# A change to a kernel

A Trainium2 kernel in Tile. Each change is traced through the code before it is run; then its result is given, and at the end why.

## The inputs

From the reference program:

~~~python
D_MODEL = 2048
BATCH = 1
SEQ = 512
DEPTH = 1
CHUNK = 64
N_META = 16
Q_BLOCK = 128
N_BRANCH = 2
BRANCH_WIDTH = D_MODEL // 2
HD_A = 128
H_A = BRANCH_WIDTH // HD_A
KV_A = H_A // 2
ROT_A = HD_A // 4
H_IDX = D_MODEL // 128
D_IDX = 64
ROT_IDX = D_IDX // 4
TOPK_MAX = 256
DK_B = 128
H_B = BRANCH_WIDTH // DK_B
DV_B = BRANCH_WIDTH // H_B
ROPE_THETA = 500000.0
EPS = 1e-6
SPLIT_SIZES = (H_A * HD_A, KV_A * HD_A, KV_A * HD_A, BRANCH_WIDTH,
               H_IDX * D_IDX, D_IDX, H_IDX,
               H_B * DK_B, H_B * DK_B, H_B * DV_B, BRANCH_WIDTH,
               N_BRANCH * D_MODEL)
N_IN = sum(SPLIT_SIZES)
kernel_name = "hybrid_dsa_hgrn2_gated_merge"
_drawn_inputs = setup_inputs
def setup_inputs(seed: int = 0) -> dict:
    key = jax.random.key(seed)
    ks = jax.random.split(key, 12)
    f32 = jnp.float32
    D = D_MODEL
    return {
        "x": jax.random.normal(ks[0], (BATCH, SEQ, D), f32),
        "meta_tokens": jax.random.normal(ks[1], (N_META, D), f32),
        "hgrn_lb_logits": 0.1 * jax.random.normal(ks[2], (DEPTH + 1, H_B * DK_B), f32),
        "norm_g": 1.0 + 0.02 * jax.random.normal(ks[3], (DEPTH, D), f32),
        "w_in": jax.random.normal(ks[4], (DEPTH, D, N_IN), f32) * D ** -0.5,
        "q_norm_g": 1.0 + 0.02 * jax.random.normal(ks[5], (DEPTH, HD_A), f32),
        "k_norm_g": 1.0 + 0.02 * jax.random.normal(ks[6], (DEPTH, HD_A), f32),
        "idx_k_norm_g": 1.0 + 0.02 * jax.random.normal(ks[7], (DEPTH, D_IDX), f32),
        "hgrn_out_norm_g": 1.0 + 0.02 * jax.random.normal(ks[8], (DEPTH, DV_B), f32),
        "w_branch": jax.random.normal(ks[9], (DEPTH, N_BRANCH, BRANCH_WIDTH, D), f32) * BRANCH_WIDTH ** -0.5,
        "w_out": jax.random.normal(ks[10], (DEPTH, D, D), f32) * D ** -0.5,
    }
def setup_inputs(seed=0):
    import zlib
    import numpy as np
    out = dict(_drawn_inputs(seed))
    spreads = {}
    factors = {'meta_tokens': 2.792,
     'hgrn_lb_logits': 8.0,
     'norm_g': 5.187,
     'q_norm_g': 8.0,
     'k_norm_g': 8.0,
     'idx_k_norm_g': 8.0,
     'hgrn_out_norm_g': 8.0}
    for name, (base, spread) in spreads.items():
        noise = np.random.default_rng([zlib.crc32(name.encode()), seed]).standard_normal(out[name].shape)
        drawn = base * np.exp(spread * noise) if base else spread * noise
        out[name] = __import__('jax').numpy.asarray(drawn.astype(out[name].dtype))
    for name, factor in factors.items():
        out[name] = (out[name] * factor).astype(out[name].dtype)
    return out
~~~

## The kernel

This version passes the check below. Parts that the changes do not touch are left out, as marked.

~~~python
from contextlib import ExitStack
import numpy as np
import concourse.bass as bass
import concourse.tile as tile
from concourse import mybir
from concourse._compat import with_exitstack
F32 = mybir.dt.float32
F32R = mybir.dt.float32r
BF16 = mybir.dt.bfloat16
U8 = mybir.dt.uint8
AF = mybir.ActivationFunctionType
OP = mybir.AluOpType
AX = mybir.AxisListType.X
D = 2048
NT = 512
NM = 16
T = NT + NM
KT = D // 128
EPS = 1e-6
TOPK = 128
NEG = -3.4e38
BIAS = -1e30
C_QA, C_KA, C_VA, C_ZA, C_QI, C_KI, C_QB, C_FB, C_IB, C_ZB, C_G = (
    0, 1024, 1536, 2048, 3072, 4096, 4176, 5200, 6224, 7248, 8272)
N_IN = 12368
LEVELS = (1, 2, 4, 8, 16, 32, 64)
KQ = (144, 272, 400, 528)
WAIT = object()
FIRST = ((0, 2), ("m", 2), (0, 1), ("m", 1), (1, 3), (0, 1), ("m", 1), (1, 1))
NEXT = {(0, 0): (1,), (0, 2): (0, "m", 1), (0, 5): (0, "m", 1), (0, 6): (2,), (0, 7): (2,), (0, 8): (3,),
        (0, 9): (2, 3), (0, 10): (2, 3), (0, 11): (3,), (0, 13): (3,), (0, 15): (2, 3), (1, 2): (2, 3),
        (1, 6): (2,)}
SPLITS = {(0, 3): 2, (0, 4): 3, (1, 9): 4, (1, 12): 5}
LAT = 180.0
ROOM = 2
SAME = {"pe": 0.0, "act": 60.0, "dve": 125.0, "pool": 60.0}
MARGIN = 300.0
NSLOT = 69
NZ = 4
class Core:
    def __init__(self, nc):
        self.nc = nc
        self.clk = {"pe": 0.0, "act": 0.0, "dve": 0.0, "pool": 0.0}
        self.wr = {}
        self.ac = {}
    def at(self, eng, cost, outs, ins):
        t = self.clk[eng]
        for a in ins:
# ... lines 49 to 66 left out
    def n(ap):
        r = 1
        for s in ap.shape[1:]:
            r *= s
        return r
    def mm(self, out, lhsT, rhs, start, stop, loose=False):
        n = self.n(rhs)
        if rhs.dtype == F32R:
            c = max(108.0, n * 0.4167 + 2.7)
        else:
            c = max(1.63 * lhsT.shape[1], n * 1.667)
        if loose:
            self.nc.tensor.matmul(out, lhsT, rhs, start=start, stop=stop, skip_group_check=True)
        else:
            self.nc.tensor.matmul(out, lhsT, rhs, start=start, stop=stop)
        return self.at("pe", c, [out], [lhsT, rhs])
    def tr(self, out, in_, ident):
        self.nc.tensor.transpose(out, in_, ident)
        return self.at("pe", 107.0, [out], [in_])
    def act(self, out, in_, f, **kw):
        self.nc.scalar.activation(out, in_, f, **kw)
        outs = [out] + ([kw["accum_out"]] if "accum_out" in kw else [])
        ins = [in_] + [v for v in kw.values() if not isinstance(v, (int, float)) and v is not kw.get("accum_out")]
        return self.at("act", 60 + 0.833 * self.n(in_), outs, ins)
    def tt(self, out, a, b, op):
        self.nc.vector.tensor_tensor(out, a, b, op=op)
        return self.at("dve", 65 + 1.042 * self.n(out), [out], [a, b])
    def ptt(self, out, a, b, op):
        self.nc.gpsimd.tensor_tensor(out, a, b, op=op)
        c = 160 * self.n(out) + 300 if op == OP.pow else 120 + 2.2 * self.n(out)
        return self.at("pool", c, [out], [a, b])
    def dma_add(self, out, a):
        self.nc.gpsimd.dma_start(out, a, accum_op=OP.add)
        return self.at("pool", 4000.0, [out], [out, a])
    def ts(self, out, a, s1, s2, op0, op1=None):
        if op1 is None:
            self.nc.vector.tensor_scalar(out, a, s1, None, op0=op0)
        else:
            self.nc.vector.tensor_scalar(out, a, s1, s2, op0=op0, op1=op1)
        ins = [a] + [s for s in (s1, s2) if s is not None and not isinstance(s, (int, float))]
        return self.at("dve", 65 + 0.53 * self.n(out), [out], ins)
    def stt(self, out, a, s, b, op0, op1):
        self.nc.vector.scalar_tensor_tensor(out, a, s, b, op0=op0, op1=op1)
        ins = [a, b] + ([] if isinstance(s, (int, float)) else [s])
        return self.at("dve", 80 + 1.042 * self.n(out), [out], ins)
    def red(self, out, a, op=OP.add):
        self.nc.vector.tensor_reduce(out, a, axis=AX, op=op)
        return self.at("dve", 65 + 1.042 * self.n(a), [out], [a])
    def dve(self, outs, ins, n, f):
        f(self.nc.vector)
        return self.at("dve", 75 + 1.042 * n, outs, ins)
    def pool(self, outs, ins, n, f):
        f(self.nc.gpsimd)
        return self.at("pool", 100 + 2 * n, outs, ins)
class Slots:
    def __init__(self, core, pool, tags, shape, space):
        self.core, self.pool, self.shape = core, pool, shape
        self.free = list(tags)
        self.last = {t: (0.0, "pe") for t in tags}
        self.tag = {}
        self.k = 0
        self.peak = 0
        self.total = len(tags)
    def get(self, name, dt=F32):
        assert self.free, "out of " + name
        t = min(self.free, key=lambda x: self.last[x][0])
        self.free.remove(t)
        self.peak = max(self.peak, self.total - len(self.free))
        self.k += 1
        a = self.pool.tile(self.shape, dt, name=f"{name}_{self.k}", tag=t)
        nm = a.tensor.name
        self.tag[nm] = t
        self.core.ac[nm] = self.last[t]
        return a
    def put(self, *aps):
        for a in aps:
            nm = a.tensor.name
            t = self.tag.pop(nm)
            self.last[t] = self.core.ac.get(nm, (0.0, "pe"))
            self.free.append(t)
    def add(self, tags):
        self.free += tags
        self.total += len(tags)
        for t in tags:
            self.last[t] = (self.core.clk["pe"], "pe")
@with_exitstack
def hybrid_kernel(ctx, tc, x, meta, vecs, w_in, rows, w_branch, w_out,
# ... lines 154 to 156 left out
    cp = ctx.enter_context(tc.tile_pool(name="consts", bufs=1))
    wp = ctx.enter_context(tc.tile_pool(name="weights", bufs=1))
    sp = ctx.enter_context(tc.tile_pool(name="slots", bufs=1))
    pp = ctx.enter_context(tc.tile_pool(name="psum", bufs=1, space=bass.MemoryType.PSUM))
    E = Core(nc)
    S = Slots(E, sp, [f"s{i}" for i in range(NSLOT)], [128, T], None)
# ... lines 163 to 166 left out
        def __init__(self, gen, prio):
            self.gen, self.prio, self.t, self.done = gen, prio, 0.0, False
        def step(self):
            try:
                r = next(self.gen)
            except StopIteration:
                self.done = True
                tasks.remove(self)
                return True
            if r is WAIT:
                return False
            self.t = r or 0.0
            return True
    def spawn(gen, prio=1):
        t = Task(gen, prio)
        i = len(tasks)
        while i and tasks[i - 1].prio > prio:
            i -= 1
        tasks.insert(i, t)
        return t
    def pump(limit=3000.0):
        moved = True
        while moved:
            moved = False
            for t in list(tasks):
                now = E.clk["pe"]
                lim = limit if t.prio < 5 else 1200.0
                if t.t + MARGIN <= now and E.clk["dve"] < now + lim and E.clk["act"] < now + limit:
                    if not t.done and t.step():
                        moved = True
                        break
    def finish(t):
        while not t.done:
            pump(1e9)
            if t.done:
                break
            nxt = [u for u in tasks if u.t > E.clk["pe"]]
            if nxt:
                E.clk["pe"] = max(E.clk["pe"], min(u.t for u in nxt))
            else:
                assert any(u.step() for u in list(tasks)), "stuck"
    need = [2]
    def bank(name):
        while len(B1.free) <= need[0]:
            yield WAIT
        return B1.get(name)
    def pair(name, keep=0):
        while len(B2.free) <= keep:
            yield WAIT
        return B2.get(name)
    def slots(name, n=1, dt=F32):
        return [S.get(name, dt) for _ in range(n)]
    def slot(name, dt=F32):
        return S.get(name, dt)
    X = {}
    blocks = [("m", NM, 0)] + [(b, 128, NM + 128 * b) for b in range(4)]
    def load_x(b, q):
        X[b] = slots("x", 4)
        for c in range(4):
            q.dma_start(X[b][c][:, :512], x[0, 128 * b:128 * b + 128, 512 * c:512 * c + 512])
    mhalf = cp.tile([128, 8], F32, name="mhalf")
    E.dve([mhalf], [], 8, lambda v: v.memset(mhalf, -0.5))
    warm = cp.tile([128, 1], F32, name="warm")
    E.act(warm, mhalf[:, 0:1], AF.Square)
    load_x(0, nc.sync)
    ident = cp.tile([128, 128], F32, name="ident")
# ... lines 233 to 237 left out
    for c in range(2):
        s = wp.tile([128, 1024], F32, name=f"xm{c}", tag=f"wh{c}")
# ... lines 240 to 244 left out
    RB = tabs[0][:, 320:512]
    tabI = tabs[1][:, 0:160].rearrange("p (b d) -> p b d", b=5)
    wi = tabs[1][:, 160:224].rearrange("p (b d) -> p b d", b=4)
    masks = cp.tile([128, 7 * 256 + 512], U8, name="masks")
    def load_consts():
        nc.sync.dma_start(RB, rows.to_broadcast([128, 192]))
        nc.sync.dma_start(tabI, tab_i)
        nc.sync.dma_start(CQ[:, :512], tab_q[:, :512])
        nc.sync.dma_start(SQ[:, :512], tab_q[:, 512:])
        nc.sync.dma_start(tabA, tab_a)
    def make_masks():
        mf = slot("mf")
        nc.sync.dma_start(mf[:, :448], masks_d)
        yield E.clk["pe"] + 3000.0
        for i in range(7):
            yield E.dve([masks], [mf], 256, lambda v: v.tensor_copy(
                masks[:, 256 * i:256 * i + 256].rearrange("p (c n) -> p c n", c=4),
                mf[:, None, 64 * i:64 * i + 64].to_broadcast([128, 4, 64])))
        yield E.dve([masks], [ident], 512, lambda v: v.tensor_copy(
            masks[:, 1792:2304].rearrange("p (c n) -> p c n", c=4), ident[:, None, :].to_broadcast([128, 4, 128])))
        S.put(mf)
    w_in2 = w_in[0]
# ... lines 267 to 269 left out
        def __init__(self, kind, c0, nc_, meta=False, mv=None, kts=KT, done=None, req=None, n=0, pre=None):
            self.kind, self.c0, self.ncols, self.meta, self.kts = kind, c0, nc_, meta, kts
            self.done, self.req, self.n, self.pre = done, req, n, pre
            self.mv = mv
            step = 8
            self.chunks = []
            for k0 in range(0, kts, step):
                ch = {"job": self, "k0": k0, "nk": step, "c0": c0, "ncols": nc_, "i": len(stream)}
                stream.append(ch)
                self.chunks.append(ch)
                ch["prep"] = len(preps_)
                preps_.append(ch)
# ... lines 282 to 297 left out
    NRAW = 6
    NWS = 3
    def load_chunk(ch):
        j, i = ch["job"], ch["i"]
        r = wp.tile([128, 1024], F32, name=f"raw{i}", tag=f"raw{i % NRAW}")
        nk, k0, c0, nc_ = ch["nk"], ch["k0"], ch["c0"], ch["ncols"]
        src = {"br": w_branch[0, j.n], "out": w_out[0]}.get(j.kind, w_in2)
        v = r[:, :nk * nc_].rearrange("p (k n) -> p k n", k=nk)
        s = src[128 * k0:128 * (k0 + nk), c0:c0 + nc_].rearrange("(k p) n -> p k n", p=128)
        nc.sync.dma_start(v, s)
        ch["raw"] = r
    def load_upto(i):
        while state["dma"] <= min(i, len(stream) - 1):
            load_chunk(stream[state["dma"]])
            state["dma"] += 1
    def split_upto(i):
        while state["split"] <= min(i, len(preps_) - 1):
            k = state["split"]
            ch = preps_[k]
            if "pair" in ch:
                prep_op(k, ch)
            else:
                split_chunk(k, ch)
            state["split"] += 1
    def hi_lo(k, src, m):
        h = wp.tile([128, 1024], F32R, name=f"wh{k}", tag=f"wh{k % NWS}")
        l = wp.tile([128, 1024], F32R, name=f"wl{k}", tag=f"wl{k % NWS}")
        E.act(h[:, :m], src, AF.Copy)
        (E.ptt if k < 6 else E.tt)(l[:, :m], src, h[:, :m].bitcast(F32), OP.subtract)
        return h, l
# ... lines 328 to 346 left out
    def sum_1(pr):
        if not hasattr(pr, "s1"):
            load_upto(pr.raw["22"]["i"])
            pr.s1 = wp.tile([128, 1024], F32, name=f"sum1_{pr.raw['11']['i']}", tag="s1")
            E.tt(pr.s1, pr.raw["21"]["raw"], pr.raw["22"]["raw"], OP.add)
    def sum_2(pr):
        if not hasattr(pr, "s2"):
            pr.s2 = wp.tile([128, 1024], F32, name=f"sum2_{pr.raw['11']['i']}", tag="s2")
            E.tt(pr.s2, pr.s1, pr.raw["11"]["raw"], OP.add)
    def sum_3(pr):
        if not hasattr(pr, "s3"):
            pr.s3 = pr.raw["21"]["raw"]
            E.dma_add(pr.s3, pr.raw["11"]["raw"])
    def sum_4(pr):
        if not hasattr(pr, "s4"):
            pr.s4 = pr.raw["12"]["raw"]
            E.dma_add(pr.s4, pr.s2)
# ... lines 364 to 381 left out
    cvec = cp.tile([128, 35], F32, name="cvec")
    MT = cp.tile([128, 256], F32, name="MT")
    lbt = cp.tile([128, 8, 4], F32, name="lbt")
    gq1 = cp.tile([128, 2], F32, name="gq1")
    tabQ = cp.tile([128, 4, 64], F32, name="tabQ")
    tabK = cp.tile([128, 5, 64], F32, name="tabK")
    def consts():
# ... lines 389 to 394 left out
        E.tt(lbt[:, :, 3], lbt[:, :, 1], lbt[:, :, 2], OP.add)
        E.dve([lbt], [lbt], 8, lambda v: v.reciprocal(lbt[:, :, 3], lbt[:, :, 3]))
        E.tt(lbt[:, :, 0], lbt[:, :, 1], lbt[:, :, 3], OP.mult)
        yield E.ts(lbt[:, :, 1], lbt[:, :, 0], -1.0, 1.0, OP.mult, OP.add)
        E.dve([gq1], [cvec], 2, lambda v: v.tensor_copy(gq1, cvec[:, 32:34]))
        E.dve([gq1], [], 2, lambda v: v.memset(gq1[0:32, :], 1.0))
        for t, o, nb in ((tabQ, 64, 4), (tabK, 128, 5)):
            E.tt(t[:, :, 0:32], tabA[:, :nb, 0:32], RB[:, None, o:o + 32].to_broadcast([128, nb, 32]), OP.mult)
# ... lines 403 to 405 left out
    st = {b: cp.tile([128, 8], F32, name=f"st{b}") for b, _, _ in blocks}
    junk = slots("junk", 2)
    def norm_x(b):
        p = NM if b == "m" else 128
        for c in range(4):
            xs, ac = X[b][c][:p, :512], st[b][:p, c:c + 1]
            if c % 2:
                E.dve([junk[c % 2], st[b]], [xs], 512, lambda v: v.scalar_tensor_tensor(
                    junk[c % 2][:p, :512], xs, 1.0, xs, op0=OP.mult, op1=OP.mult, accum_out=ac))
            else:
# ... lines 416 to 427 left out
    def halves(a):
        return a[:, :528].rearrange("p (a b) -> p a b", a=2)
    def tok(b):
        o = 128 * b + (8 if b < 2 else 16)
        return slice(o, o + 128)
# ... lines 433 to 437 left out
        pb = B1.get("px")
# ... lines 439 to 474 left out
    CQ, SQ = slot("cq"), slot("sq")
    def ki_task(kw):
        pb = yield from pair("pki")
# ... lines 478 to 514 left out
        pb = yield from pair("pki")
# ... lines 516 to 529 left out
    def idx_task(j, xq):
        a, b = slot("qpx"), slot("qxc")
        n = 512
        mask = [(i + 8 if i < 8 else (i - 8 if i < 16 else i)) for i in range(32)]
        E.dve([a], [xq], n, lambda v: v.stream_shuffle(a[:, :n], xq[:, :n], mask))
        E.tt(b[:, :n], xq[:, :n], CQ[:, :n], OP.mult)
        E.tt(a[:, :n], a[:, :n], SQ[:, :n], OP.mult)
# ... lines 537 to 550 left out
        for i in range(2):
            hd = 2 * j + i
            for qt in range(4):
                kq = KQ[qt]
                lq = st_[i][:, 128 * qt:128 * qt + 128]
                if kq > 512:
                    pb = yield from pair("psc")
                    for c in range(2):
                        E.mm(pb[:, c, :264], lq, kkH[:, 264 * c:264 * c + 264], True, False)
                        e = E.mm(pb[:, c, :264], lq, kkL[:, 264 * c:264 * c + 264], False, True)
                    v = pb[:, :, :264]
                else:
                    pb = yield from bank("psc")
                    E.mm(pb[:, :kq], lq, kkH[:, :kq], True, False)
                    e = E.mm(pb[:, :kq], lq, kkL[:, :kq], False, True)
                    v = pb[:, :kq]
                yield e
# ... lines 568 to 585 left out
    def topk_done():
        return len(topk_tasks) == 4 and all(t.done for t in topk_tasks)
    bias = [cp.tile([128, k], BF16, name=f"bias{k}") for k in KQ]
    def topk_task(qt):
# ... lines 590 to 592 left out
        sc = score[qt][:, :kq]
        E.dve([sc], [], 64, lambda v: v.memset(sc[0:64, kq - 64:kq], NEG))
        ws = slot("tk")
        w = ws[:, :kq]
        m8 = cp.tile([128, 8], F32, name=f"m8_{qt}")
        src = sc
        for r in range(TOPK // 8):
            E.dve([m8], [src], kq, lambda v: v.max(m8, src))
            e = E.dve([w], [src, m8], kq, lambda v: v.match_replace(w, m8, src, NEG))
            src = w
            yield e
# ... lines 604 to 609 left out
    KM, VX = MT[:, 0:64], MT[:, 64:128]
    vxd = tc.dram_tile([128, 64], F32, name="vxd")
    stored = set()
    def dram(name, w):
        return tc.dram_tile([128, w], F32, name=name)
# ... lines 615 to 618 left out
    def room(n, keep=4):
        while len(S.free) < n + keep:
            yield WAIT
    def keep_out(moves, tiles, e, key):
        yield e
        for dst, src in moves:
            nc.sync.dma_start(dst, src if src.dtype == F32 else src.bitcast(F32))
        S.put(*tiles)
        stored.add(key)
    def back_T(y, p, pbv):
        for b in range(4):
            e = E.tr(pbv[:, p * b:p * b + p], y[:p, 128 * b:128 * b + 128], ident[:p, :p])
        return e
    def split_T(dst, pbv, gcol, dl, c0, n):
        E.act(dst[:, c0:c0 + n], pbv, AF.Copy, scale=gq1[:, gcol:gcol + 1])
        return E.stt(dl[:, c0:c0 + n], pbv, gq1[:, gcol:gcol + 1], dst[:, c0:c0 + n].bitcast(F32),
                     OP.mult, OP.subtract)
    def ka_task(g, xk):
        yield from room(2)
        pb = yield from bank("pka")
# ... lines 639 to 646 left out
        pb = yield from bank("pka")
# ... lines 648 to 677 left out
        pb = yield from bank("pva")
# ... lines 679 to 708 left out
        e = E.tt(vS[64:80, :512], pm[:16], vS[0:16, :512].bitcast(F32), OP.subtract)
        B1.put(pm)
        yield e
    zad = [tc.dram_tile([128, 512], F32, name=f"zad{h}") for h in range(8)]
    yd = [tc.dram_tile([128, 512], F32, name=f"yd{h}") for h in range(8)]
    def spill(dst, s, e, key=None):
        yield e
        nc.sync.dma_start(dst, s[:, :512])
        S.put(s)
        if key:
            y_out.add(key)
    y_out = set()
    small = [cp.tile([128, 16], F32, name=f"small{i}") for i in range(2)]
    SC = 128.0 ** -0.5
    def q_task(h, xq):
        yield from room(2)
        pb = yield from bank("pqa")
        for b in range(4):
            e = E.tr(pb[:, 128 * b:128 * b + 128], xq[:, 128 * b:128 * b + 128], ident)
        S.put(xq)
        yield e
        y, e = yield from norm_rope(pb.rearrange("p (b d) -> p b d", b=4), 128, 4, tabQ, "qa")
        B1.put(pb)
        yield e
        yield from room(2)
        pb = yield from bank("pqa")
        e = back_T(y, 128, pb)
        yield e
        qH, qL = slot("qH", F32R), slot("qL", F32R)
        e = split_T(qH, pb, 0, qL, 0, 512)
        S.put(y)
        B1.put(pb)
        spawn(keep_out([(qd_[h][0], qH[:, :512]), (qd_[h][1], qL[:, :512])], (qH, qL), e, ("q", h)), 0)
    att = {}
    def att_task(h):
        g = h // 2
        while not vx3 or h and att.get(h - 1, 0) < 1 or not topk_done():
            yield WAIT
        yield from room(2 if g in kTH else 6, 6)
        if g not in kTH:
            for d, src, n in ((kTH, kd_[g][0], T), (kTL, kd_[g][1], T), (vH, vd_[g][0], 512), (vL, vd_[g][1], 512)):
                d[g] = slot("kv", F32R)
                nc.sync.dma_start(d[g][:, :n].bitcast(F32), src)
        qH, qL = slot("qH", F32R), slot("qL", F32R)
        for i, t in enumerate((qH, qL)):
            nc.sync.dma_start(t[:, :512].bitcast(F32), qd_[h][i])
        yield E.clk["pe"] + 7000.0
        while h and att[h - 1] < 2 or len(S.free) < 8:
            yield WAIT
        sm = small[h % 2]
        ps, pbs, vs = {}, {}, {}
        for qt in (3, 2, 1, 0):
            kq = KQ[qt]
            sl = slice(128 * qt, 128 * qt + 128)
            if kq > 512:
                pb = yield from pair("plg")
                parts = [(pb[:, c, :264], slice(264 * c, 264 * c + 264)) for c in range(2)]
                vs[qt] = pb[:, :, :264]
            else:
                if qt:
                    pb = yield from bank("plg")
                vs[qt] = pb[:, :kq] if qt else pb[:, KQ[1]:KQ[1] + kq]
                parts = [(vs[qt], slice(0, kq))]
            pbs[qt] = pb
            for o, ks in parts:
                E.mm(o, qH[:, sl], kTH[g][:, ks], True, False)
                E.mm(o, qH[:, sl], kTL[g][:, ks], False, False)
                e = E.mm(o, qL[:, sl], kTH[g][:, ks], False, True)
            if qt == 3:
                e3 = e
        S.put(qH, qL)
        att[h] = 1
        yield e3
        col = lambda qt, i: sm[:, 4 * qt + i:4 * qt + i + 1]
        for qt in (3, 2, 1, 0):
            kq = KQ[qt]
            xs = ps[qt] = slot("lg")
            f2 = (lambda a: a.rearrange("p (a b) -> p a b", a=2)) if kq > 512 else (lambda a: a)
            E.dve([xs, sm], [pbs[qt], bias[qt]], kq, lambda vv: vv.tensor_tensor_reduce(
                f2(xs[:, :kq]), vs[qt], f2(bias[qt][:, :]), SC, NEG, OP.add, OP.max, col(qt, 0)))
            if qt != 1:
                (B2 if kq > 512 else B1).put(pbs[qt])
        allc = lambda i: sm.rearrange("p (q i) -> p q i", i=4)[:, :, i]
        E.ts(allc(1), allc(0), -1.0, None, OP.mult)
        for qt in (3, 2, 1, 0):
            xs = ps[qt][:, :KQ[qt]]
            e = E.act(xs, xs, AF.Exp, bias=col(qt, 1), accum_out=col(qt, 2))
        yield e
        E.dve([sm], [sm], 4, lambda vv: vv.reciprocal(allc(3), allc(2)))
        for qt in (3, 2, 1, 0):
            xs = ps[qt][:, :KQ[qt]]
            e = E.act(xs, xs, AF.Copy, scale=col(qt, 3))
        att[h] = 2
        pv_tasks.append(spawn(pv_task(h, ps, e), 1))
    pv_tasks = []
    def pv_task(h, ps, e):
        g = h // 2
        gs = slice(128 * g, 128 * g + 128)
        for t in pv_tasks[:h]:
            while not t.done:
                yield WAIT
        yield e
        vS, pS, v3 = vx3
        po = yield from bank("pov")
        z = None
        def turn(b):
            q0 = max(b, 0)
            kp = 128 if b >= 0 else 16
            ks = slice(16 + 128 * b, 144 + 128 * b) if b >= 0 else slice(0, 16)
            pb = yield from bank("ppt")
            for qt in range(q0, 4):
                e = E.tr(pb[:kp, 128 * (qt - q0):128 * (qt - q0) + 128], ps[qt][:, ks], ident)
            if b >= 0 and b < 3:
                S.put(ps[b])
            if b == 2:
                S.put(ps[3])
            return pb, e
        pb, e = yield from turn(3)
        yield e
        for b in (3, -1, 0, 1, 2):
            n = 512 - 128 * max(b, 0)
            kp = 128 if b >= 0 else 16
            if b == 3:
                tH, tL = slot("pT"), None
                e = E.act(tH[:, :n], pb[:, :n], AF.Copy)
            elif b < 0:
                E.act(pS[0:16, :n], pb[:16, :n], AF.Copy)
                E.act(pS[64:80, :n], pb[:16, :n], AF.Copy)
                e = E.tt(pS[32:48, :n], pb[:16, :n], pS[0:16, :n].bitcast(F32), OP.subtract)
            else:
                tH, tL = slot("pTH", F32R), slot("pTL", F32R)
                E.act(tH[:, :n], pb[:, :n], AF.Copy)
                e = E.tt(tL[:, :n], pb[:, :n], tH[:, :n].bitcast(F32), OP.subtract)
            B1.put(pb)
            if b == 3:
                z = slot("za")
                nc.sync.dma_start(z[:, :512], zad[h])
            if b != 2:
                pb, e2 = yield from turn(0 if b == -1 else (-1 if b == 3 else b + 1))
            yield e
            o = po[:, 512 - n:]
            if b == 3:
                E.mm(o, v3[:, gs], tH[:, :n], True, False, loose=True)
                S.put(tH)
            elif b < 0:
                E.mm(o, vS[:96, gs], pS[:96, :n], False, False, loose=True)
            else:
                wh, wl = vH[g][:, 128 * b:128 * b + 128], vL[g][:, 128 * b:128 * b + 128]
                E.mm(o, wh, tH[:, :n], False, False, loose=True)
                E.mm(o, wh, tL[:, :n], False, False, loose=True)
                e = E.mm(o, wl, tH[:, :n], False, b == 2, loose=True)
                S.put(tH, tL)
        yield e
        e = E.tt(z[:, :512], po, z[:, :512], OP.mult)
        B1.put(po)
        if h % 2 == 1:
            S.put(kTH[g], kTL[g], vH[g], vL[g])
        if h == 7:
            S.put(*vx3)
        yield e
        yH[0, h], yL[0, h] = slot("yH", F32R), slot("yL", F32R)
        E.act(yH[0, h][:, :512], z[:, :512], AF.Copy)
        e = E.tt(yL[0, h][:, :512], z[:, :512], yH[0, h][:, :512].bitcast(F32), OP.subtract)
        S.put(z)
        yield e
    hg = {}
    on_tasks = []
    AT = []
    zd = [tc.dram_tile([128, 512], F32, name=f"zd{h}") for h in range(8)]
    VM = [cp.tile([128, 16], F32, name=f"VM{i}") for i in range(2)]
    LB = []
    def lb_task():
        LB.append((yield from pair("phl")))
        E.dve([LB[0]], [], 512, lambda v: v.memset(LB[0][:, 0], 0.0))
    def hgrn_task(h, prev):
        while prev and not prev.done:
            yield WAIT
        while not all(i in hg[h] for i in ("q", "k", "v")):
            yield WAIT
        yield hg[h]["t"]
        q, f, k, vx = (hg[h][i] for i in ("q", "f", "k", "v"))
        while not LB:
            yield WAIT
        while len(S.free) < 3:
            yield WAIT
        at = AT[0]
        mt, vt = MT, slot("vt")
        pm = LB[0][:, 1, :]
        pb = yield from bank("phv")
        E.tr(pm[:16, :128], VM[h % 2], ident)
        for c in range(4):
            e = E.tr(pb[:, 128 * c:128 * c + 128], vx[:, tok(c)], ident)
        S.put(vx)
        qa = slot("QA")
        yield max(e, E.tt(qa[:, :512], q[:, :512], f[:, 16:528], OP.mult))
        E.act(vt[:, :512], pb, AF.Copy)
        E.act(mt[:16, 0:128], pm[:16, :128], AF.Copy)
        B1.put(pb)
        pb = yield from bank("phd")
        for c in range(4):
            e = E.mm(pb[:, 128 * c:128 * c + 128], k[:, 16 + 128 * c:144 + 128 * c], q[:, 128 * c:128 * c + 128],
                     True, True)
        yield e
        E.dve([at], [pb], 512, lambda v: v.copy_predicated(at[:, :512], masks[:, 1792:2304], pb))
        B1.put(pb)
        S.put(q)
        tt_ = slot("TT")
        tcur, toff = f, 0
        nxt = 0
        for li, m in enumerate(LEVELS):
            pb = LB[0][:, 0, 256 * (li % 2):256 * (li % 2) + 256]
            qv = qa[:, :512].rearrange("p (b w m) -> p b w m", w=2, m=m)
            w = max(2 * m, 32)
            nr = w // (2 * m)
            ns = min(w, 64) if m == 64 else 32
            for c in range(4):
                for j in range(128 // w):
                    e = E.mm(pb[w * j:w * j + ns, 64 * c + w // 2 * j:64 * c + w // 2 * (j + 1)],
                             k[:, 16 + 128 * c + w * j:16 + 128 * c + w * j + ns],
                             qv[:, (128 * c + w * j) // (2 * m):(128 * c + w * j) // (2 * m) + nr, 1, :], True, True)
            yield e
            E.dve([at], [pb], 256, lambda v: v.copy_predicated(
                at[:, :512].rearrange("p (b w m) -> p b w m", w=2, m=m)[:, :, 1, :],
                masks[:, 256 * li:256 * li + 256].rearrange("p (b m) -> p b m", m=m),
                pb.rearrange("p (b m) -> p b m", m=m)))
            if m < 16:
                kv = k[:, :528]
                n = 528 // m
                roff = 16 // m
            else:
                kv = k[:, 16:528]
                n = 512 // m
                roff = 0
                if m == 16:
                    toff += 1
            tv = tcur[:, toff:toff + n].rearrange("p (b w) -> p b w", w=2)
            tr_ = tcur[:, toff + roff:toff + roff + 512 // m].rearrange("p (b w) -> p b w", w=2)
            kv = kv.rearrange("p (b w m) -> p b w m", w=2, m=m)
            E.tt(kv[:, :, 0, :], kv[:, :, 0, :], tv[:, :, 1:2].to_broadcast([128, n // 2, m]), OP.mult)
            e = E.tt(qv[:, :, 1, :], qv[:, :, 1, :], tr_[:, :, 0:1].to_broadcast([128, 256 // m, m]), OP.mult)
            e = E.tt(tt_[:, nxt:nxt + n // 2], tv[:, :, 0], tv[:, :, 1], OP.mult)
            tcur, toff = tt_, nxt
            nxt += n // 2
            if li == 0:
                S.put(f)
            yield e
        pb = yield from bank("phk")
        E.tr(pm[:16, 128:256], k[:, 0:16], ident)
        for c in range(3):
            e = E.tr(pb[:, 128 * c:128 * c + 128], k[:, 16 + 128 * c:144 + 128 * c], ident)
        S.put(k)
        yield e
        kd = slot("kd")
        E.act(mt[:16, 128:256], pm[:16, 128:256], AF.Copy)
        e = E.act(kd[:, :384], pb[:, :384], AF.Copy)
        B1.put(pb)
        yield e
        while not S.free or "z" not in hg[h]:
            yield WAIT
        z = slot("hz")
        nc.scalar.dma_start(z[:, :512], zd[h])
        pb = yield from bank("phs")
        E.mm(pb[:, 0:128], mt[:, 128:256], mt[:, 0:128], True, True)
        for c in range(3):
            e = E.mm(pb[:, 128 * c + 128:128 * c + 256], kd[:, 128 * c:128 * c + 128],
                     vt[:, 128 * c:128 * c + 128], True, True)
        S.put(kd)
        yield e
        ss = slot("S")
        E.act(ss[:, 0:128], pb[:, 0:128], AF.Copy)
        for c in range(3):
            e = E.stt(ss[:, 128 * c + 128:128 * c + 256], ss[:, 128 * c:128 * c + 128],
                      tt_[:, toff + c:toff + c + 1], pb[:, 128 * c + 128:128 * c + 256], OP.mult, OP.add)
        B1.put(pb)
        S.put(tt_)
        yield e
        po = yield from bank("pho")
        for c in range(4):
            cs = slice(128 * c, 128 * c + 128)
            E.mm(po[:, cs], at[:, cs], vt[:, cs], True, False)
            e = E.mm(po[:, cs], qa[:, cs], ss[:, cs], False, True)
        S.put(vt, qa, ss)
        yield e
        sq, on = slot("hsq"), slot("on")
        sv = sq[:, :512].rearrange("p (b d) -> p b d", b=4)
        pv = po.rearrange("p (b d) -> p b d", b=4)
        r = sq[:, 512:528]
        E.act(sv, pv, AF.Square)
        E.red(r[:, 0:4], sv)
        E.ts(r[:, 4:8], r[:, 0:4], 1.0 / 128, EPS, OP.mult, OP.add)
        e = E.ptt(r[:, 8:12], r[:, 4:8], mhalf[:, 0:4], OP.pow)
        yield e
        e = E.tt(on[:, :512].rearrange("p (b d) -> p b d", b=4), pv, r[:, 8:12, None].to_broadcast([128, 4, 128]),
                 OP.mult)
        S.put(sq)
        B1.put(po)
        if h == 7:
            S.put(at)
            B2.put(LB[0])
        yield e
        on_tasks.append(spawn(gate_task(h, on, z), 1))
    def gate_task(h, on, z):
        pb = yield from bank("pht")
        for c in range(4):
            e = E.tr(pb[:, 128 * c:128 * c + 128], on[:, 128 * c:128 * c + 128], ident)
        S.put(on)
        yield e
        e = E.stt(z[:, :512], pb, cvec[:, 34:35], z[:, :512], OP.mult, OP.mult)
        B1.put(pb)
        spawn(spill(yd[h], z, e, ('y', h)), 0)
        yield e
    def silu_mul(b, name):
        s = slot(name)
        E.act(s[:, :512], b, AF.Sigmoid)
        E.tt(s[:, :512], b, s[:, :512], OP.mult)
        B1.put(b)
        return s
    def copy_pair(b, name):
        s = slot(name)
        for i in range(2):
            E.act(s[:, 16 + 256 * i:272 + 256 * i], b[i][:, 8:264], AF.Copy)
            E.act(s[:, 8 * i:8 * i + 8], b[i][:, 0:8], AF.Copy)
        B1.put(*b)
        return s
    def d_kiwi(b):
        s = slot("kw")
        E.act(s[:80, 16:272], b[:80, 0, 8:264], AF.Copy)
        E.act(s[:80, 0:8], b[:80, 0, 0:8], AF.Copy)
        E.act(s[:80, 8:16], b[:80, 0, 264:272], AF.Copy)
        E.act(s[:80, 272:528], b[:80, 1, :256], AF.Copy)
        B2.put(b)
        spawn(ki_task(s), 0)
    def d_qi(j):
        def f(b):
            s = slot("xqi")
            E.act(s[:, :512], b, AF.Copy)
            B1.put(b)
            spawn(idx_task(j, s), 1)
        return f
    def d_za(h):
        def f(g):
            s, e = silu(g, "zs")
            spawn(spill(zad[h], s, e), 0)
        return f
    hg_tasks = []
    def meta8(t):
        return t.rearrange("p (a b) -> p a b", a=2)
    def d_ka(g):
        def f(x):
            E.act(meta8(KM[:, 16 * g:16 * g + 16]), halves(x)[:, :, 0:8], AF.Copy)
            spawn(ka_task(g, x), 1)
        return f
    def d_va(g):
        def f(x):
            E.act(meta8(VX[:, 16 * g:16 * g + 16]), halves(x)[:, :, 0:8], AF.Copy)
            spawn(va_task(g, x), 1)
        return f
    def d_qa(h):
        return lambda x: spawn(q_task(h, x), 1)
    def silu(g, name):
        s = main_slot(name)
        E.act(s[:, :512], g[:, :512], AF.Sigmoid)
        e = E.tt(s[:, :512], g[:, :512], s[:, :512], OP.mult)
        S.put(g)
        return s, e
    def d_qb(h):
        def f(g):
            hg.setdefault(h, {})["q"] = silu(g, "hq")[0]
        return f
    def d_fb(h):
        def f(g):
            s = slot("hf")
            E.act(s[:, 16:528].rearrange("p (a b) -> p a b", a=2), halves(g)[:, :, 8:264], AF.Sigmoid)
            E.act(s[:, 0:16].rearrange("p (a b) -> p a b", a=2), halves(g)[:, :, 0:8], AF.Sigmoid)
            S.put(g)
            E.ts(s[:, :528], s[:, :528], lbt[:, h, 1:2], lbt[:, h, 0:1], OP.mult, OP.add)
            k = slot("hk")
            hg[h]["t"] = E.ts(k[:, :528], s[:, :528], -1.0, 1.0, OP.mult, OP.add)
            hg[h]["f"], hg[h]["k"] = s, k
            if h == 0:
                assert len(stored) == 17
                AT.append(slot("attn"))
                spawn(lb_task(), 1)
                E.pool([MT], [], 128, lambda v: v.memset(MT, 0.0))
                E.pool([AT[0]], [], T // 2, lambda v: v.memset(AT[0], 0.0))
            hg_tasks.append(spawn(hgrn_task(h, hg_tasks[-1] if hg_tasks else None), 1))
        return f
    def d_ib(h):
        def f(g):
            E.act(VM[h % 2].rearrange("p (a b) -> p a b", a=2), halves(g)[:, :, 0:8], AF.Copy)
            hg[h]["v"] = g
        return f
    def d_zb(h):
        def f(b):
            s = silu_mul(b, "hz")
            hg.setdefault(h, {})["z"] = 1
            spawn(spill(zd[h], s, E.clk["dve"] + LAT), 0)
        return f
    def d_zp(h):
        def f(g):
            s, e = silu(g, "hz")
            hg.setdefault(h, {})["z"] = 1
            spawn(spill(zd[h], s, e), 0)
        return f
    TB = {}
# ... lines 1114 to 1141 left out
    def place_t3(k0):
        for k in range(k0, k0 + 4):
            h, l = TB[k]["t3"]
            E.act(h, TB[k]["t3f"], AF.Copy)
            E.tt(l, TB[k]["t3f"], h.bitcast(F32), OP.subtract)
            if k % 2:
                S.put(TB[k]["t3s"])
    SEVEN = (("11", "11", "x", 0), ("s2", "t2", "y", 0), ("12", "21", "x", 1), ("s3", "t3", "y", 1),
             ("s1", "t1", "z", 0), ("22", "t4", "w", 0), ("s4", "22", "z", 1))
    def main_slot(name):
        while not S.free:
            pump(1e9)
            if not S.free:
                E.clk["pe"] += 200
                assert E.clk["pe"] < 4e6, "no slot for " + name
        return slot(name)
    def run_pair(pr, nxt, late, last):
        w = pr.w
        bk, W, V = {}, slice(0, w), slice(w, 2 * w)
        for i, (wn, tn, bn, on_) in enumerate(SEVEN):
# ... lines 1162 to 1166 left out
            for k in range(8):
                th, tl = (t[:, 264 - w:264] for t in TB[k][tn])
                st_ = k == 0 and not on_
                E.mm(b, op["h"][k], th, st_, False, loose=True)
                E.mm(b, op["h"][k], tl, False, False, loose=True)
                E.mm(b, op["l"][k], th, False, k == 7, loose=True)
                pump()
            if i == 0:
# ... lines 1175 to 1229 left out
    def quarter(t, c, i, j):
        return t[0, 256 * j:256 * j + 256, c + 256 * i:c + 256 * i + 256].rearrange("(b p) n -> p b n", p=128)
    def load_xq(c):
        for i in range(2):
            for j in range(2):
                q = XQ[c, i, j] = slot("xq")
                nc.scalar.dma_start(q[:, :512].rearrange("p (b n) -> p b n", b=2), quarter(x, c, i, j))
    def store_q(c, i, j):
        q = XQ[c, i, j]
        nc.sync.dma_start(quarter(out, c, i, j), q[:, :512].rearrange("p (b n) -> p b n", b=2))
        S.put(q)
    def run_out(pr, nxt):
# ... lines 1242 to 1251 left out
        for i, (wn, tn, _, _) in enumerate(SEVEN):
# ... lines 1253 to 1257 left out
            for tb, kk in [(tb, kk) for tb in range(2) for kk in range(4)] if ends else \
# ... lines 1259 to 1261 left out
                a, z = r == kk == tb == 0, r == 1 and kk == 3
                E.mm(o, th, op["h"][kk], a, False, loose=True)
                E.mm(o, th, op["l"][kk], False, False, loose=True)
                E.mm(o, tl, op["h"][kk], False, z, loose=True)
                if ends and kk == 3:
                    hv = slice(256 * tb, 256 * tb + 256)
# ... lines 1268 to 1309 left out
    def load_gates(n, p):
        if (n, p) == (0, 7):
            g = slots("gate", 2)
        else:
            g = wp.tile([128, 1024], F32, name=f"g{n}_{p}", tag=("s2", "s1")[p % 2])
            g = [g[:, 0:512], g[:, 512:1024]]
        for i in range(2):
            nc.sync.dma_start(g[i][:, :512], gd[n][p + 8 * i])
            gate[n, p + 8 * i] = g[i]
    merged, TM = {}, {}
    yH, yL = {}, {}
    def load_y(a, b):
        yr = slots("yr", b - a)
        for h in range(a, b):
            nc.scalar.dma_start(yr[h - a][:, :512], yd[h])
        return yr
    def split_y(src, n):
        for h in range(8):
            yH[n, h], yL[n, h] = slot("yH", F32R), slot("yL", F32R)
            E.act(yH[n, h][:, :512], src[h][:, :512], AF.Copy)
            e = E.tt(yL[n, h][:, :512], src[h][:, :512], yH[n, h][:, :512].bitcast(F32), OP.subtract)
            S.put(src[h])
            yield e
# ... lines 1333 to 1377 left out
    def d_gate(n, j, c0):
        def f(g):
            E.act(g[:, c0:512], g[:, c0:512], AF.Sigmoid)
            nc.sync.dma_start(gd[n][j], g[:, :512])
            S.put(g)
        return f
    t_task = []
    def pre_t():
        t_task.extend(spawn(tops_task(i), 2) for i in range(2))
    def req_br(n, p):
        def f():
            if p == 0:
                if n:
                    load_gates(1, 0)
                else:
                    while len(pv_tasks) < 8 or not all(t.done for t in pv_tasks):
                        pump(1e9)
                        E.clk["pe"] += 200
            if p < 7:
                load_gates(n, p + 1)
            elif n == 1:
                load_gates(0, 0)
# ... lines 1400 to 1406 left out
    def two(a, b, **kw):
        jobs.append(Pair("pair", a[0], b[0], 0, 8, 8, 128, done=(a[1], b[1]), **kw))
    Q, Z, A, QA = ([(c + 128 * h, d(h)) for h in range(8)] for c, d in
                   ((C_QB, d_qb), (C_ZB, d_zp), (C_ZA, d_za), (C_QA, d_qa)))
    gates = [(n, j) for n in (1, 0) for j in range(0, 16, 2)]
    def gate_pair():
        n, j = gates.pop(0)
        c = C_G + D * n + 128 * j
        two((c, d_gate(n, j, 256)), (c + 128, d_gate(n, j + 1, 0)), f=AF.Sigmoid)
# ... lines 1416 to 1442 left out
    def mm3(o, ch, kk, kt, mh, ml, a, z):
        E.mm(o, ch["h"][kk], mh, a, False)
        E.mm(o, ch["h"][kk], ml, False, False)
        E.mm(o, ch["l"][kk], mh, False, z)
    stream[1], stream[2] = stream[2], stream[1]
    preps_[1], preps_[2] = preps_[2], preps_[1]
# ... lines 1449 to 1452 left out
    pb = B1.get("pc")
# ... lines 1454 to 1462 left out
    def step(b, n=1):
        for _ in range(n):
            next(gens[b], None)
# ... lines 1466 to 1474 left out
    def prep_next():
        p = next(preps, None)
        if p:
            prep(*p)
# ... lines 1479 to 1500 left out
    for k in E.clk:
        E.clk[k] = max(E.clk[k], E.clk["pe"]) + (2500.0 if k in ("dve", "act") else 0.0)
    npair, late = 0, []
    first_out = min(i for i, j in enumerate(jobs) if j.kind == "out")
# ... lines 1505 to 1552 left out
_INS = ["x", "meta", "vecs", "w_in", "rows", "w_branch", "w_out",
        "ident", "tab_q", "tab_a", "tab_i", "masks"]
_OUTS = [((1, 512, 2048), "float32")]
def _rope(rot):
    pos = np.arange(T, dtype=np.float32)
    inv = np.power(np.float32(500000.0), -np.arange(0, rot, 2, dtype=np.float32) / np.float32(rot)).astype(np.float32)
    ang = pos[:, None] * inv[None, :]
    return np.cos(ang).astype(np.float32), np.sin(ang).astype(np.float32)
def _tok(a):
    r = np.zeros((128, 5, a.shape[1]), np.float32)
    r[:, :4] = a[NM:].reshape(4, 128, -1).transpose(1, 0, 2)
    r[:NM, 4] = a[:NM]
    return r
def _shape_consts():
# ... lines 1567 to 1572 left out
    tab_q = np.concatenate([np.tile(c64, (2, 1))[:, NM:], np.tile(s64, (2, 1))[:, NM:]], 1)
    s = np.arange(128)[:, None]
    parts = []
    for m in LEVELS:
        i = np.arange(64)[None, :]
        p = i // m
        mk = (s >= 2 * p * m) & (s < (2 * p + 1) * m)
        parts.append(mk)
    masks = np.concatenate(parts, 1).astype(np.float32)
    return {"ident": np.eye(128, dtype=np.float32), "tab_q": np.ascontiguousarray(tab_q),
            "tab_a": tab_a, "tab_i": tab_i, "masks": masks}
def kernel(**inputs):
    import concourse.bacc as _bacc
# ... lines 1586 to 1591 left out
    data = {
        "x": c(i["x"]), "meta": c(i["meta_tokens"]), "w_in": c(i["w_in"]),
        "w_branch": c(i["w_branch"]), "w_out": c(i["w_out"]),
        "vecs": c(np.concatenate([i["norm_g"].reshape(16, 128), i["hgrn_lb_logits"].reshape(16, 128), i["q_norm_g"], i["k_norm_g"],
                                  i["hgrn_out_norm_g"]], 0)),
        "rows": c(np.concatenate([i["idx_k_norm_g"][0], qg[:32], swap(qg), kg[:32], swap(kg)])[None]),
# ... lines 1598 to 1601 left out
    for name in _INS:
        a = data[name]
        arrays[f"in_{name}_dram"] = a
        args.append(nc.dram_tensor(f"in_{name}_dram", a.shape, mybir.dt.from_np(a.dtype), kind="ExternalInput").ap())
    for k, (shape, dtype) in enumerate(_OUTS):
        dt = mybir.dt.from_np(np.dtype(dtype))
        args.append(nc.dram_tensor(f"out_{k}_dram", shape, dt, kind="ExternalOutput").ap())
# ... lines 1609 to 1613 left out
~~~

## The check

Each version is built for the chip and then run in the instruction-level simulator with its race detector on. The run must end, and the outputs must be finite and agree with the reference within bounds. A version can fail by a data race, a semaphore race, a deadlock, NaN or inf, wrong values, a read of memory that it has not written, or a refusal by the build. The simulator fills memory that was never written with NaN and refuses most reads of bytes that still belong to an earlier tile. Tile gives a tile its slot at its first write; tiles of one tag take their slots in the order in which the code first writes them, while other ready work may be reordered; a deadlock over slots is found when the kernel is built.

## Change 1, to the kernel above

~~~diff
--- before.py
+++ after.py
@@ -906,10 +906,14 @@
         B1.put(pb)
         pb = yield from bank("phd")
         for c in range(4):
-            e = E.mm(pb[:, 128 * c:128 * c + 128], k[:, 16 + 128 * c:144 + 128 * c], q[:, 128 * c:128 * c + 128],
-                     True, True)
-        yield e
-        E.dve([at], [pb], 512, lambda v: v.copy_predicated(at[:, :512], masks[:, 1792:2304], pb))
+            for j in range(0, 128, 32):
+                o = 128 * c + j
+                e = E.mm(pb[j:j + 32, o:o + 32], k[:, 16 + o:48 + o], q[:, o:o + 32], True, True)
+        yield e
+        for j in range(0, 128, 32):
+            at_, mk, pv = (t.rearrange("p (c n) -> p c n", c=4)[j:j + 32, :, j:j + 32]
+                           for t in (at[:, :512], masks[:, 1792:2304], pb))
+            E.dve([at], [pb], 128, lambda v: v.copy_predicated(at_, mk, pv))
         B1.put(pb)
         S.put(q)
         tt_ = slot("TT")
~~~

### Trace

1. One hunk, in `hgrn_task`, in three parts.
 - The four 128x128 matmuls into bank `phd` become sixteen 32x32 ones, with new local `o` and loop `j`.
 - The single `copy_predicated` of 512 columns becomes four, each over 32 partitions by 4 chunks by 32 columns of `at`, `masks` and `pb`.
 - New locals are `at_` and `mk`; `pv` is already a local further down. No pool, tag, dtype or `yield` count changes.

2. Matmul shapes. `e = E.mm(pb[j:j + 32, o:o + 32], k[:, 16 + o:48 + o], q[:, o:o + 32], True, True)` with `o = 128 * c + j`.
 - First trip (c=0, j=0): out is partitions 0..31, columns 0..31; `k` 16..47; `q` 0..31.
 - Middle trip (c=2, j=64): o=320, out partitions 64..95, columns 320..351; `k` 336..367; `q` 320..351.
 - Last trip (c=3, j=96): o=480, out partitions 96..127, columns 480..511; `k` 496..527; `q` 480..511.
 - `k` has T = 528 columns, so 527 is the last legal one. The stationary operand is [128, 32] and the moving one [128, 32], giving a [32, 32] output. The offset of 16 skips the meta columns, as the old `k[:, 16 + 128 * c:...]` did. Shapes and bounds agree.

3. Is an output start at 32, 64 or 96 legal? The Trainium skill's TensorE page places column tiles at 0/32/64/96, taken from the output's start partition. Each output begins on such a boundary and spans 32 partitions, one quadrant. All contract over 128 partitions, so they share one row tile; the PSUM page's collision between row tiles does not arise, and different column tiles may use one bank.

4. Does one matmul's start spoil another's result? Each start clears the bits, not the data, over the bank and the quadrant written. For quadrant 0 the order is c=0 columns 0..31, c=1 columns 128..159, c=2 columns 256..287, c=3 columns 384..415. The columns are disjoint and every product is a single `True, True` matmul, so nothing adds later and the earlier data stay.

5. Which bytes does the vector engine now read from `pb`? The view is `t.rearrange("p (c n) -> p c n", c=4)[j:j + 32, :, j:j + 32]`.
 - j=0: partitions 0..31, columns 0..31, 128..159, 256..287, 384..415.
 - j=64: partitions 64..95, columns 64..95, 192..223, 320..351, 448..479.
 - j=96: partitions 96..127, columns 96..127 up to 480..511.
 These are exactly the blocks of steps 2 and 4. The unwritten off-diagonal blocks of `phd` would be NaN or old data, but no later line reads them: the next line is `B1.put(pb)`.

6. Does the copy still fill the whole diagonal? `masks[:, 1792:2304]` is filled from `ident[:, None, :]` repeated four times, so element (p, c, n) is set when n = p. For p in j..j+31, n = p lies in columns j..j+31 of every chunk. All 128 x 4 diagonal entries fall inside the four views. The entries dropped had mask zero and were never stored; `at` keeps its zeros from `v.memset(AT[0], 0.0)` and the level copies.

7. Operand legality of the four copies. `at_` and `mk` are SBUF and start at partition j; `pv` is PSUM and starts at j. Thus all operands share one quadrant, and the vector page's differing-quadrant condition on `CopyPredicated` does not apply within an instruction. All three views are [32, 4, 32]; the mask stays U8 and the data fp32. Only one tensor comes from PSUM. Partition moves go through dim 0 only.

8. Late binding or shadowing? The generator expression is unpacked at once, and `f(self.nc.vector)` calls the lambda inside `E.dve`, so `at_, mk, pv` are current. `pv` is reassigned by `pv = po.rearrange(...)` before its later use, and `j` is reset by the level loop. `o` has no other use in this function.

9. Ordering. The copies read `pb` after sixteen matmuls, and `B1.put(pb)` follows the last copy in the code. Tile orders the tensor accesses: matmuls before copies, copies before the bank's next owner. `S.put(q)` also stays after the last matmul reading `q`.

10. The modelled clock. If `q` and `k` are F32, `mm` costs max(1.63·32, 32·1.667) = 53.3 each, 853 in all, against 4·213.4 = 853 before. The DVE cost is 4·(75 + 133.4) = 833 against 608. The 225 ns shift per head can reorder `pump` choices. The printed waits on `S.free`, `bank` and `room` still gate the takes; `run_pair` is partly left out, so no failed assertion follows from printed lines.

11. Weighing. No step yields a fault. The riskiest new access is the partial read of `pb`, closed by the match of `pb[j:j + 32, o:o + 32]` with the sliced views. A disturbed slot schedule is the residual doubt. The forecast is a pass.

Verdict before the run: it passes the check (chance of passing: 91 in 100).

### Result

The version passed the check. It also gave the right result on a Trainium2 chip.

## Why change 1 passed

A near version read memory that it had not written, or went out of bounds:

~~~text
RuntimeError: Attempt to read data for psum tensor phd_192_6545 (id: 212) accessed memory that's potentially conflicting with
  - pqa_181_6055 (line 136, id: 200)
  - py_186_6261 (line 136, id: 205)
~~~

From that version to this one:

~~~diff
--- before.py
+++ after.py
@@ -911,5 +911,8 @@
                 e = E.mm(pb[j:j + 32, o:o + 32], k[:, 16 + o:48 + o], q[:, o:o + 32], True, True)
         yield e
-        E.dve([at], [pb], 512, lambda v: v.copy_predicated(at[:, :512], masks[:, 1792:2304], pb))
+        for j in range(0, 128, 32):
+            at_, mk, pv = (t.rearrange("p (c n) -> p c n", c=4)[j:j + 32, :, j:j + 32]
+                           for t in (at[:, :512], masks[:, 1792:2304], pb))
+            E.dve([at], [pb], 128, lambda v: v.copy_predicated(at_, mk, pv))
         B1.put(pb)
         S.put(q)
~~~

The change could most easily have broken at the read of `pb`. The matmuls now write only the 32x32 blocks `pb[j:j + 32, o:o + 32]`, a quarter of the bank; the rest of `phd` is never written by this tile. The four reads use `[j:j + 32, :, j:j + 32]` of the view `"p (c n) -> p c n"`, which for each `j` names exactly the columns 128c+j to 128c+j+31 that the matmuls wrote on those partitions. Nothing is lost: the mask part `masks[:, 1792:2304]` is the identity repeated four times, so every nonzero entry lies in those blocks.

The near version has the same sixteen matmuls but keeps `v.copy_predicated(at[:, :512], masks[:, 1792:2304], pb)`. The mask does not limit what is read: the operand is all 512 columns on 128 partitions. Its message names `phd_192_6545` as holding bytes that conflict with the earlier tiles `pqa_181_6055` and `py_186_6261`. The deciding rule, that the simulator refuses most reads of bytes that still belong to an earlier tile, this `copy_predicated` read among them, comes from the check's description and the message. What the full-width read would do on a chip is not run.

The trace in hindsight. The forecast was right. Step 5 decided it: it listed the columns that the sliced reads take for j = 0, 64 and 96 and matched them with the matmul outputs; step 6 showed that no diagonal entry is dropped. Recounted, the bounds of step 2 (last `k` column 527 of 528) and the costs of step 10 (16 x 53.3 = 853; 833 against 608) hold. Step 10 rested partly on left-out lines of `run_pair`; the pass settles its doubt about the shifted slot schedule for this build, and the chip run confirms the result there.

To carry over. When matmuls are narrowed to blocks of a PSUM tile, check that every later read of that tile is narrowed to the same blocks, or that the rest was first written through the same tile, as the `memset` of `LB[0]` does for the level copies; a predicate mask of zeros does not exempt the unwritten part from being read.
